# A change to a kernel

A Trainium2 kernel in raw Bass. Each change is traced through the code before it is run; then its result is given, and at the end why.

## The inputs

From the reference program:

~~~python
D_MODEL = 1024
BATCH = 1
SEQ = 512
DEPTH = 2
N_MIXERS = 2
EPS = 1e-6
NEG_INF = -1e30
HG_HEADS = 8
HG_DK = 128
HG_DV = D_MODEL // HG_HEADS
HG_CHUNK = 64
NSA_HEADS = 16
NSA_KV = 4
NSA_GROUP = NSA_HEADS // NSA_KV
NSA_HD = D_MODEL // NSA_HEADS
CMP_LEN = 32
CMP_STRIDE = 16
SEL_LEN = 64
SEL_TOPK = 16
WINDOW = 512
Q_BLOCK = 32
FORCED_SCORE = 1e4
D_FF = 2816
CONV_W = 3
DEPTH_2 = 1
FFN_RES_WEIGHT = 0.5
CONV_DIM = D_MODEL
CONV_K = 3
GLA_HEADS = 4
GLA_DK = D_MODEL // 2 // GLA_HEADS
GLA_DV = D_MODEL // GLA_HEADS
GLA_QK = GLA_HEADS * GLA_DK
GLA_V = GLA_HEADS * GLA_DV
GATE_RANK = 16
GATE_TAU = 16.0
CHUNK = 64
IN_SIZES = (CONV_DIM, CONV_DIM, CONV_DIM, GLA_QK, GLA_QK, GLA_V, GATE_RANK, GLA_V, D_MODEL, D_MODEL)
IN_COLS = sum(IN_SIZES)
SPLIT_POINTS = tuple(int(s) for s in np.cumsum(IN_SIZES)[:-1])
_drawn_inputs = setup_inputs
def setup_inputs(seed=0):
    out = dict(first_inputs(seed))
    for name, value in second_inputs(seed + 1).items():
        if name != "x":
            out[name + "_2"] = value
    return out
def setup_inputs(seed=0):
    import zlib
    import numpy as np
    out = dict(_drawn_inputs(seed))
    spreads = {}
    factors = {'norm_mix': 4.277,
     'norm_ffn': 4.864,
     'hg_gnorm': 8.0,
     'nsa_cmp_pe': 4.323,
     'ffn_conv_b': 7.454,
     'norm_ffn1_g_2': 5.104,
     'norm_mix_g_2': 2.9,
     'gate_b_2': 4.664,
     'gla_norm_g_2': 96.659,
     'norm_ffn2_g_2': 36.008,
     'final_norm_g_2': 20.286}
    for name, (base, spread) in spreads.items():
        noise = np.random.default_rng([zlib.crc32(name.encode()), seed]).standard_normal(out[name].shape)
        drawn = base * np.exp(spread * noise) if base else spread * noise
        out[name] = __import__('jax').numpy.asarray(drawn.astype(out[name].dtype))
    for name, factor in factors.items():
        out[name] = (out[name] * factor).astype(out[name].dtype)
    return out
~~~

## The kernel

This version passes the check below. Parts that the changes do not touch are left out, as marked.

~~~python
import numpy as np
import concourse.bass as bass
from concourse import mybir
from contextlib import ExitStack
ALU = mybir.AluOpType
ACT = mybir.ActivationFunctionType
F32 = mybir.dt.float32
F32R = mybir.dt.float32r
U32 = mybir.dt.uint32
AX = mybir.AxisListType
P = 128
T = 512
# ... lines 13 to 24 left out
NSA_HEADS, NSA_GROUPS, HD = 16, 4, 64
CMP_LEN, CMP_STRIDE = 32, 16
NCMP = (T - CMP_LEN) // CMP_STRIDE + 1
# ... lines 28 to 32 left out
COLS = {}
# ... lines 34 to 52 left out
    def up(self, *key):
        self.count += 1
        self.points[key] = self.count
        return self.sem
# ... lines 57 to 65 left out
    def wait_ge(self, sem, value):
        if value > self.seen.get(sem.name, 0):
            self.seen[sem.name] = value
            self.eng.wait_ge(sem, value)
# ... lines 70 to 86 left out
def stream_plan():
    ada = [[("a", "ada", (l, g, kp), UNIT) for g in range(12) for kp in range(4)] for l in range(2)]
    def fm(name, tiles):
        return [("w", name, (n,), UNIT) for n in tiles]
    def mix(main, extra):
        out, e = [], 0
        for i, u in enumerate(main):
            out.append(u)
            want = (i + 1) * len(extra) // len(main)
            out += extra[e:want]
            e = want
        return out
    def tm(name, groups):
        return [("w", name, (g, kp), UNIT) for g in groups for kp in range(4)]
    def down(name):
        return [("w", name, (n, k0), min(8, FT - k0) * P) for n in range(KT) for k0 in range(0, FT, 8)]
    def up(name):
        return fm(name, [t for j in range(FT) for t in (j, FT + j)])
    heads = [u for h in range(8) for name in ("hg_f", "hg_q", "hg_g") for u in fm(name, [h])]
    values = tm("hg_v", range(2))
    plan = ada[0][:16] + values[:4]
# ... lines 108 to 115 stand in the diff
    plan += fm("b_conv", [8 * s + i for i in range(8) for s in (1, 2, 0)])
    for i in range(8):
        plan += fm("b_ga", [i]) + fm("b_out_conv", [i])
    plan += fm("b_glr", [0])
    plan += tm("b_v", range(2))
    for h in range(4):
        plan += fm("b_k", [h]) + fm("b_q", [h]) + fm("b_r", [2 * h, 2 * h + 1])
    plan += fm("b_gb", range(8)) + fm("b_out_gla", range(8))
    plan += fm("b_o", range(8)) + up("bup2") + down("bdown2")
    return plan
PLACE = {0: 0, 1: 512, 3: 896, 2: 1024}
BANK_TILES, BANK_WIDTH = ((0,), (1, 3), (2,)), (512, 512, 256)
OFF_Q = [0, 128, 384, 768]
NSA_STEPS = [(pair, half, 4 * (2 * (pair // 4) + half) + pair % 4) for pair in range(8) for half in range(2)]
K_CHUNKS = [(k0, min(8, FT - k0)) for k0 in range(0, FT, 8)]
def build(nc, dram):
    plan = stream_plan()
    units = [u for u, entry in enumerate(plan) if entry[0] == "w"]
    n_w = len(units)
    with ExitStack() as ctx:
# ... lines 136 to 142 left out
        filled = mark("psum_filled")
# ... lines 144 to 148 left out
        nsa_act, nsa_vec, nsa_pool = mark("nsa_act"), mark("nsa_vec"), mark("nsa_pool")
# ... lines 150 to 198 left out
        def col(name, i=0, n=1):
            a, _ = COLS[name]
            return cols[:, a + i:a + i + n]
        place, emptied = {}, {}
        def bank(*key):
            return psum[place.get(key, 0)]
        def src_of(u):
            kind, name, index, n = plan[u]
# ... lines 207 to 228 left out
        hg_v = hg_take("v_tm", [P, 4, D])
# ... lines 230 to 259 left out
        v_tm = nsa_take("v", [P, 4, 8, HD])
# ... lines 261 to 263 left out
        kv_c = at("nsa_kv_c", shared, [P, 2, 4, T])
        cw1 = at("nsa_cw1", shared + 16 * KB, [P, 2, 16, HD])
        nsa_q = [nsa_take(f"q{i}", [P, T], F32R) for i in range(3)]
        bias_h = ada_acc
        dist = nsa_take("dist", [P, T])
        pc_t = nsa_take("pc_t", [P, T])
# ... lines 270 to 273 left out
        cw2 = nsa_take("cmp_w2", [HD, 2, HD])
        z = nsa_take("z", [HD, 2, 4, NCMP])
        pe_bias = nsa_take("pe_bias", [HD, 2])
        kc_hi = nsa_take("kc_hi", [P, 4, NC2], F32R)
        kc_lo = nsa_take("kc_lo", [P, 4, NC2], F32R)
        vc = nsa_take("vc", [NCMP, 4, HD])
# ... lines 280 to 308 left out
        first_of = {}
        for n, u in enumerate(units):
            first_of.setdefault(plan[u][1], n)
# ... lines 312 to 325 left out
        def tensor_program(e):
            w = Queue(e)
            walk = Walk()
            G, S, O = Ring(range(4)), Ring(range(4, 7)), Ring([7])
            holder = {}
            rest, mod_ring = [None], [S]
# ... lines 332 to 339 left out
            def fold(keep=0):
                while len(walk.sums) > keep:
                    l, g, a = walk.sums.pop(0)
                    begun = (l, g, 1) in ON_TENSOR
                    out = bank("mod", l, g)[:, 4:8] if begun else open_bank(mod_ring[0], "mod", l, g)
                    w.wait_ge(*ada_added(l, g, 3))
                    w.wait_ge(*constants("ones"))
                    for i in range(4):
                        m = e.matmul(out[:, i:i + 1], ada_acc[a][:, i * P:(i + 1) * P], ones[:, 0:1], start=True, stop=True)
                    m.then_inc(filled.up("mod", l, g), 1)
# ... lines 350 to 352 left out
            def step():
                kind, name, index, n = plan[walk.u]
# ... lines 355 to 358 left out
                elif index[2] == 0:
                    fold(keep=1)
# ... lines 361 to 363 left out
            def part_of_mod(u, l, g, kp):
# ... lines 365 to 367 left out
                for i in range(4):
                    for j in range(2):
                        m = e.matmul(out[:, i:i + 1], staged[u][:, j * T + i * P:j * T + (i + 1) * P],
                                     c_act[:, 2 * kp + j:2 * kp + j + 1], start=j == 0, stop=j == 1)
                m.then_inc(filled.up("mod_part", l, g, kp), 1)
            def take(*names):
                q = walk.taken
                follow(q + (len(names) if rest[0] is not None else 4))
                for i, n in enumerate(names):
                    assert plan[units[q + i]][1:3] == n, (plan[units[q + i]], n)
                walk.taken += len(names)
                return list(range(q, q + len(names)))
            def follow_ahead(n):
                for _ in range(2):
# ... lines 382 to 384 left out
            def multiply(outs, qs, tokens, src, ready, k0, nk, first, last, keys, between=None, w0=0):
                for i in range(nk):
                    k = k0 + i
                    ws = slice((w0 + i) * P, (w0 + i + 1) * P)
                    if between is not None and i == between[0]:
                        between[1]()
                    for out, q, key in zip(outs, qs, keys):
# ... lines 392 to 394 left out
                        x_hi, x_lo = (t[:, tokens] for t in src(k))
# ... lines 396 to 418 left out
            def products(norm, names, src=None, ready=None, folds=True):
                qs = take(*((n, (i,)) for n, i in names))
                outs = [open_bank(G, n, i) for n, i in names]
                if src is not None:
                    multiply(outs, qs, FULL, src, ready, 0, KT, True, True, names)
                elif rest[0] is not None:
                    rest[0] = None
                    firsts = [(*n, "half") for n in names]
                    multiply(outs, qs, HALVES[0], rows(h_hi, h_lo), h_made(norm, 0), 0, KT, True, True, firsts,
                             (1, lambda: means(norm, 1)))
                    follow_ahead(len(names))
                    multiply(outs, qs, HALVES[1], rows(h_hi, h_lo), h_made(norm, 1), 0, KT, True, True, names)
                    filled.also("h_read", norm)
                else:
                    between = None
                    if late_norm[0] is not None:
                        late_norm[0] = None
                        between = (4, lambda: means(norm, 2))
                    multiply(outs, qs, FULL, rows(h_hi, h_lo), h_made(norm, 1), 0, KT, True, True, names, between)
                    filled.also("h_read", norm)
                if folds:
                    fold()
            def token_products(norm, name, group):
                outs = [open_bank(G, name, group, tok) for tok in range(4)]
                for kp in range(4):
                    q, = take((name, (group, kp)))
                    hi, lo = w_hi[q % SPLIT_SLOTS], w_lo[q % SPLIT_SLOTS]
                    w.wait_ge(*weights_lo(q))
                    for tok in range(4):
                        c = slice(tok * P, (tok + 1) * P)
                        if kp == 0 and tok == 2 and rest[0] is not None:
                            rest[0] = None
                            means(norm, 1)
                            follow_ahead(1)
                        for j in range(2):
                            k = 2 * kp + j
                            ws = slice(j * T, (j + 1) * T)
                            w.wait_ge(*norm_vec("h", norm, k, 0 if tok < 2 else 1))
                            e.matmul(outs[tok], h_hi[:, k, c], hi[:, ws], start=k == 0, stop=False)
                            e.matmul(outs[tok], h_hi[:, k, c], lo[:, ws], start=False, stop=False)
                            m = e.matmul(outs[tok], h_lo[:, k, c], hi[:, ws], start=False, stop=k == KT - 1)
                        if kp == 3 or tok == 3:
                            m.then_inc(filled.up(name, group, tok) if kp == 3 else filled.up("part", q), 1)
                    filled.also("unit", q)
                    filled.also("h_read", norm)
                    fold()
            def add_to_x(s, src, ready, begin=0):
# ... lines 466 to 470 left out
                for n in range(begin, full):
                    out = open_bank(G, s.name, n)
                    for k0, nk in s.chunks:
                        q, = unit(n, (k0, nk))
                        whole = k0 + nk == end
                        multiply([out], [q], FULL, src, ready, k0, nk, k0 == 0, whole, [(s.name, n) if whole else ("part", q)])
                        fold()
# ... lines 478 to 482 left out
                for k0, nk in s.chunks[:-2]:
                    q, = unit(n, (k0, nk))
                    for half in range(2):
                        multiply([outs[half]], [q], HALVES[half], src, ready, k0, nk, k0 == 0, False, [("part", q)])
                    fold()
                late = s.chunks[-2:]
                qs = unit(n, *late)
                for half in range(2):
                    for i, ((k0, nk), q) in enumerate(zip(late, qs)):
                        whole = i == len(late) - 1
                        between = (4, lambda: means(s.norm, 0)) if half == 1 and i == 0 else None
                        multiply([outs[half]], [q], HALVES[half], src, ready, k0, nk, k0 == 0, whole,
                                 [(s.name, n, half) if whole else ("part", q)], between)
                rest[0] = s.norm
                if s.norm == LAST_NORM:
                    means(s.norm, 1)
            def ffn(f):
                up, down, conv, norm = FFNS[f]
                for j in range(FT):
                    products(norm, [(up, j), (up, FT + j)])
                add_to_x(down, rows(mid_hi, mid_lo), lambda k: ffn_vec("mid", f, k))
            while walk.u < 17:
                step()
                if walk.u in (4, 8):
                    fold()
# ... lines 508 to 514 left out
            fold()
# ... lines 516 to 519 left out
            def hg_product(name, h, folds=False):
# ... lines 521 to 524 left out
                if folds:
                    fold()
# ... lines 527 to 583 left out
                multiply([outs[n]], [qs[n]], FULL, rows(on_hi, on_lo), lambda k: hg_vec("split", k), k0, nk, k0 == 0, last,
                         [("hg_out", n) if last else ("part", qs[n], k0)], w0=k0)
            out_part(0, 0, 6)
            fold()
            mod_ring[0] = S
            hg_mean_of_squares(6)
            hg_scores(7)
            out_part(1, 0, 6)
            hg_states(7)
            out_part(2, 0, 6)
            hg_output(7)
            outs.append(open_bank(G, "hg_out", 3))
            out_part(3, 0, 6)
            hg_mean_of_squares(7)
            for n in range(4):
                out_part(n, 6, 1)
            for n in range(4):
# ... lines 601 to 606 stand in the diff
            out = open_bank(G, "nsa_gate", 0)[0:48, :]
            w.wait_ge(*weights_lo(q))
            for k in range(KT):
                ws = slice(48 * k, 48 * k + 48)
                e.matmul(out, hi[:, ws], h_hi[:, k, :], start=k == 0, stop=False)
                e.matmul(out, hi[:, ws], h_lo[:, k, :], start=False, stop=False)
# ... lines 613 to 626 stand in the diff
            for kv in range(2):
                for l in range(16):
                    m = e.matmul(out[0:HD, kv:kv + 1], cw1[:, kv, l, :], col("pe", 16 * kv + l), start=l == 0, stop=l == 15)
            m.then_inc(filled.up("pe"), 1)
            out = open_bank(S, "cmp")
            w.wait_ge(*nsa_act("kv_c", 3))
            w.wait_ge(*nsa_vec("kv_c", 3))
            for kv in range(2):
                to = out[0:HD, 4 * NCMP * kv:4 * NCMP * (kv + 1)].rearrange("p (g n) -> p g n", g=4)
                for l in range(16):
                    tokens = kv_c[:, kv, :, l:l + CMP_STRIDE * (NCMP - 1) + 1:CMP_STRIDE]
                    m = e.matmul(to, cw1[:, kv, l, :], tokens, start=l == 0, stop=l == 15)
            m.then_inc(filled.up("cmp"), 1)
            products(2, [("nsa_kv", 4)])
            out = open_bank(S, "kc")
            w.wait_ge(*nsa_act("z", 1))
            e.matmul(out[0:HD, 0:4 * NCMP], cw2[:, 0, :], z[:, 0, :, :].rearrange("p g n -> p (g n)"),
                     start=True, stop=True).then_inc(filled.up("kc"), 1)
            out = open_bank(S, "vc")
            for g in range(4):
                m = e.matmul(out[0:NCMP, HD * g:HD * g + HD], z[:, 1, g, :], cw2[:, 1, :], start=True, stop=True)
            m.then_inc(filled.up("vc"), 1)
            for i in (6, 5, 7):
                products(2, [("nsa_kv", i)])
            G3, HQ = Ring(range(3)), Ring([3])
            q_unit, q_out = [None], [None]
            def query_part(pair, k0, nk):
                if k0 == 0:
                    q_unit[0], = take(("nsa_q", (pair,)))
                    q_out[0] = open_bank(HQ, "nsa_q", pair)
                last = k0 + nk == KT
                multiply([q_out[0]], [q_unit[0]], FULL, rows(h_hi, h_lo), h_made(2, 1), k0, nk, k0 == 0, last,
                         [("nsa_q", pair) if last else ("part", q_unit[0], k0)], w0=k0)
                if last:
                    filled.also("h_read", 2)
            def compressed_scores(n):
# ... lines 663 to 666 left out
                for i in range(4):
                    to = out[:, NC2 * i:NC2 * (i + 1)]
                    lhs = nsa_q[n % 3][:, i * P:(i + 1) * P]
# ... lines 670 to 672 left out
            def branch_scores(n, br, i):
                pair, par, _ = NSA_STEPS[n]
                keys, wd = k2[pair // 4], (i + 1) * P
                out = open_bank(S, "s", n, br, i)
                lhs = nsa_q[n % 3][:, i * P:(i + 1) * P]
# ... lines 678 to 700 left out
            def branch_values(n, br):
# ... lines 702 to 707 left out
                for b, tiles in enumerate(BANK_TILES):
                    w.wait_ge(*nsa_act("pt", n, br, b))
                    for j in tiles:
                        wd, a = T - j * P, PLACE[j]
                        m = e.matmul(out[:, j * P:T], v_tm[:, j, 4 * br + g, :], probs_t[br][:, a:a + wd], start=br == 0 and j == 0,
                                     stop=br == 1 and j == 2)
                    m.then_inc(filled.up("val", n, br, b), 1)
            def compressed_values(n):
                w.wait_ge(*nsa_act("pc_t", n))
                w.wait_ge(*nsa_act("vc"))
                e.matmul(head_rows(n), vc[:, NSA_STEPS[n][2] // 4, :], pc_t[0:NCMP, :], start=False,
# ... lines 719 to 773 left out
            for i in range(8):
                products(5, [("b_conv", 8 + i)])
                products(5, [("b_conv", 16 + i)])
                products(5, [("b_conv", i)])
            for i in range(8):
                products(5, [("b_ga", i)])
                products(5, [("b_out_conv", i)], rows(c_hi, c_lo), lambda k: conv_vec("c", k))
            products(5, [("b_glr", 0)])
# ... lines 782 to 860 left out
            for i in range(8):
                products(5, [("b_out_gla", i)], rows(g_hi, g_lo), lambda k: gla_vec("split", k))
# ... lines 863 to 865 left out
        def scalar_program(e):
            w = Queue(e)
            walk = Walk()
            rest, late_norm = [None], [None]
            def step():
                kind, name, index, n = plan[walk.u]
                if kind == "w":
# ... lines 873 to 876 left out
                    e.activation(w_hi[q % SPLIT_SLOTS][:, 0:n], source[:, 0:n], ACT.Copy).then_inc(weights_hi.up(q), 1)
# ... lines 878 to 882 left out
            def take(n=1):
                split_to(walk.taken + (n if rest[0] is not None else 4))
                walk.taken += n
            def square(norm, k, half, tokens, weight=None):
                which = 0 if weight is None else 1
# ... lines 888 to 893 left out
                if weight is None:
# ... lines 895 to 918 left out
            def norm_tiles(norm, tiles, half, during=(), limit=SPLIT_SLOTS):
                tokens = FULL if half == 2 else HALVES[half]
                name, layer, which, two = NORMS[norm]
                for k in tiles:
                    v, hi = hl32[:, k, tokens], h_hi[:, k, tokens]
                    w.wait_ge(*norm_vec("value", norm, k, half))
                    if layer is None:
                        e.activation(hi, v, ACT.Copy).then_inc(norm_act.up("hi", norm, k, half), 1)
# ... lines 927 to 931 left out
            def finish_norm(n):
                norm, rest[0] = rest[0], None
                inverse_rms(norm, 1)
                norm_tiles(norm, range(6, KT), 0)
                norm_tiles(norm, range(KT), 1, during=(3, 5), limit=walk.taken - n + 4)
            def load_log_exp():
                e.preload_act_table_set("natural_log_exp_and_others")
            def gained(norm, k):
                w.wait_ge(*norm_vec("value", norm, k))
                e.activation(h_hi[:, k, :], hl32[:, k, :], ACT.Copy).then_inc(norm_act.up("hi", norm, k), 1)
            def add_to_x(s):
                for n in range(KT if s.norm in LATE else KT - 1):
                    for _ in s.chunks:
                        take()
                    square(s.norm, n, 0, FULL)
                    if s.weight is not None:
# ... lines 948 to 953 left out
                for _ in s.chunks[:-2]:
                    take()
                take(len(s.chunks[-2:]))
                for half in range(2):
# ... lines 958 to 960 left out
                    if s.weight is not None:
                        square(s.norm, KT - 1, half, HALVES[half], s.weight)
                rest[0] = s.norm
# ... lines 964 to 967 left out
            def ffn(f):
                up, down, conv, norm = FFNS[f]
                for j in range(FT):
                    if rest[0] is not None:
                        take(2)
                        finish_norm(2)
                    else:
                        take(2)
                    if late_norm[0] is not None:
# ... lines 977 to 979 left out
                    w.wait_ge(*ffn_vec("scaled" if conv is None else "conv", f, j))
                    e.activation(s, s, ACT.Silu).then_inc(ffn_act.up("silu", f, j), 1)
                    w.wait_ge(*ffn_vec("product", f, j))
                    e.activation(mid_hi[:, j, :], s, ACT.Copy).then_inc(ffn_act.up("mid", f, j), 1)
# ... lines 984 to 988 left out
            e.activation(lb[:, :], lb[:, :], ACT.Sigmoid).then_inc(start_act.up("lb"), 1)
# ... lines 990 to 997 left out
            for g in range(2):
                for kp in range(4):
                    take()
                for tok in range(4):
                    w.wait_ge(*filled("hg_v", g, tok))
                    e.activation(hg_v[:, tok, g * T:(g + 1) * T], bank("hg_v", g, tok), ACT.Copy).then_inc(hg_act.up("v", g, tok), 1)
                    emptied["hg_v", g, tok] = hg_act("v", g, tok)
            for h in range(10):
# ... lines 1006 to 1010 left out
                if 0 <= late < 8:
# ... lines 1012 to 1014 left out
                    e.activation(hg_g[late % 2][:, :], bank("hg_g", late), ACT.Sigmoid).then_inc(hg_act.up("g", late), 1)
                if h < 8:
# ... lines 1017 to 1020 left out
                    e.activation(f, bank("hg_f", h), ACT.Sigmoid).then_inc(hg_act.up("f", h), 1)
                    if h >= 1:
                        w.wait_ge(*hg_vec("weighed", h - 1))
                    e.activation(hg_kq[:, 0, :], bank("hg_f", h), ACT.Sigmoid, scale=-1.0).then_inc(hg_act.up("k", h), 1)
# ... lines 1025 to 1037 left out
                if 0 <= late < 8:
# ... lines 1039 to 1041 left out
                    e.activation(hg_kst[:, :, :].rearrange("p a b -> p (a b)"), bank("hg_kst", late),
                                 ACT.Copy).then_inc(hg_act.up("kst", late), 1)
# ... lines 1044 to 1061 left out
                    w.wait_ge(*filled("hg_q", h))
                    if h >= 1:
                        w.wait_ge(*hg_vec("weighed", h - 1))
                    e.activation(hg_kq[:, 1, :], bank("hg_q", h), ACT.Identity, scale=one_m_lb[:, h:h + 1]).then_inc(hg_act.up("q", h), 1)
                    emptied["hg_q", h] = hg_act("q", h)
                    w.wait_ge(*hg_vec("squares", h))
                    e.activation(squares, squares, ACT.Exp).then_inc(hg_act.up("squares", h), 1)
                if older >= 0:
                    w.wait_ge(*hg_vec("gated", older))
                    e.activation(on_hi[:, older, :], hg_g[older % 2][:, :], ACT.Copy).then_inc(hg_act.up("split", older), 1)
                if h < 8:
                    take()
                if 0 <= late < 8:
                    w.wait_ge(*filled("hg_o", late))
                    if late >= 1:
                        w.wait_ge(*filled("hg_mean", late - 1))
                    e.activation(hg_sq[:, :], bank("hg_o", late), ACT.Square).then_inc(hg_act.up("square", late), 1)
# ... lines 1079 to 1097 stand in the diff
                for par in range(2):
                    src = bank("nsa_kv", tile)[64 * par:64 * par + 64, :]
# ... lines 1100 to 1106 stand in the diff
                    w.wait_ge(*filled("nsa_kv", i))
                    src = bank("nsa_kv", i)[0:64, :]
# ... lines 1109 to 1115 stand in the diff
                if i == 3:
                    w.wait_ge(*filled("cmp"))
                    w.wait_ge(*nsa_vec("pe_bias"))
                    for kv in range(2):
                        a = kv * 4 * NCMP
                        e.activation(z[:, kv, :, :].rearrange("p g n -> p (g n)"), bank("cmp")[0:HD, a:a + 4 * NCMP],
                                     ACT.Silu, bias=pe_bias[:, kv:kv + 1]).then_inc(nsa_act.up("z", kv), 1)
                    emptied["cmp",] = nsa_act("z", 1)
                if i == 4:
                    src = bank("kc")[0:HD, 0:4 * NCMP].rearrange("p (g n) -> p g n", n=NCMP)
                    w.wait_ge(*filled("kc"))
                    w.wait_ge(*nsa_pool("kc_zero"))
                    for half in range(2):
                        e.activation(kc_hi[64 * half:64 * half + 64, :, 0:NCMP], src, ACT.Copy).then_inc(nsa_act.up("kc", half), 1)
                    w.wait_ge(*filled("vc"))
                    e.activation(vc[:, :, :].rearrange("p g d -> p (g d)"), bank("vc")[0:NCMP, 0:4 * HD], ACT.Copy).then_inc(nsa_act.up("vc"), 1)
                    emptied["vc",] = nsa_act("vc")
            def queries(pair):
                w.wait_ge(*filled("nsa_q", pair))
                for half in range(2):
# ... lines 1136 to 1138 left out
                    e.activation(nsa_q[n % 3][0:64, :], bank("nsa_q", pair)[64 * half:64 * half + 64, :], ACT.Copy).then_inc(nsa_act.up("q", n), 1)
            def branch_exp(n, br, i):
# ... lines 1141 to 1145 left out
                e.activation(dst, dst, ACT.Exp, scale=-1.0, bias=maxes[n % 2][:, 1 + br, i:i + 1],
                             accum_out=sums[n % 2][:, 1 + br, i:i + 1]).then_inc(nsa_act.up("exp", n, br, i), 1)
            def branch_copy(n, br):
                for b, wd in enumerate(BANK_WIDTH):
# ... lines 1150 to 1152 left out
                    e.activation(probs_t[br][:, 512 * b:512 * b + wd], bank("pt", n, br, b)[:, 0:wd],
                                 ACT.Copy).then_inc(nsa_act.up("pt", n, br, b), 1)
                    emptied["pt", n, br, b] = nsa_act("pt", n, br, b)
            def compressed_copy(n):
# ... lines 1157 to 1159 left out
                e.activation(pc_t[0:NCMP, :], bank("ct", n)[0:NCMP, :], ACT.Copy).then_inc(nsa_act.up("pc_t", n), 1)
                emptied["ct", n] = nsa_act("pc_t", n)
            def result(n):
                pair, half, _ = NSA_STEPS[n]
                at_ = slice(64 * half, 64 * half + 64)
                w.wait_ge(*filled("val", n, 1, 2))
                e.activation(no_tiles(pair)[0][at_, :], bank("no", n)[at_, :], ACT.Copy).then_inc(nsa_act.up("o", n), 1)
            take()
            queries(0)
            for n in range(18):
# ... lines 1170 to 1178 left out
                if n < 16:
# ... lines 1180 to 1182 left out
                    e.activation(cb, cb, ACT.Exp, scale=HD ** -0.5).then_inc(nsa_act.up("cexp", n), 1)
# ... lines 1184 to 1201 left out
            for i in range(8):
                for s in range(3):
                    take()
                    if rest[0] is not None:
                        finish_norm(1)
# ... lines 1207 to 1209 left out
                e.activation(conv_a[i % 3][:, :], bank("b_conv", 8 + i), ACT.Copy).then_inc(conv_act.up("cc", i), 1)
                emptied["b_conv", 8 + i] = conv_act("cc", i)
                w.wait_ge(*conv_vec("gated", i))
                e.activation(c_hi[:, i, :], conv_y[i % 3][:, :], ACT.Copy).then_inc(conv_act.up("c", i), 1)
            for i in range(8):
# ... lines 1215 to 1219 left out
                e.activation(a, bank("b_ga", i), ACT.Sigmoid).then_inc(conv_act.up("ga", i), 1)
# ... lines 1221 to 1223 left out
            e.activation(glr[:, :], bank("b_glr", 0)[0:16, :], ACT.Copy).then_inc(gla_act.up("glr"), 1)
            emptied["b_glr", 0] = gla_act("glr")
            def gla_values(g):
                for kp in range(4):
                    take()
                for tok in range(4):
                    w.wait_ge(*filled("b_v", g, tok))
                    e.activation(gla_v[:, tok, g * T:(g + 1) * T], bank("b_v", g, tok), ACT.Copy).then_inc(gla_act.up("v", g, tok), 1)
                    emptied["b_v", g, tok] = gla_act("v", g, tok)
            def key_queries(h, i):
# ... lines 1234 to 1237 left out
                e.activation(gla_kq[:, i, :], bank(name, h), ACT.Copy,
# ... lines 1239 to 1246 left out
            def keys_copy(h):
# ... lines 1248 to 1250 left out
                e.activation(gla_kst[:, :, :].rearrange("p a b -> p (a b)"), bank("gla_kst", h), ACT.Copy).then_inc(gla_act.up("kst", h), 1)
# ... lines 1252 to 1277 left out
            def gla_gate(r):
                w.wait_ge(*filled("b_r", r))
                w.wait_ge(*(gla_vec("split", r - 4) if r >= 4 else gla_vec("sum", r)))
                e.activation(gla_r[r % 4], bank("b_r", r), ACT.Sigmoid).then_inc(gla_act.up("r", r), 1)
            def result_high(h):
                for i in (2 * h, 2 * h + 1):
                    w.wait_ge(*gla_vec("gated", i))
                    e.activation(g_hi[:, i, :], gla_r[i % 4], ACT.Copy).then_inc(gla_act.up("split", i), 1)
            def second_gate(i):
# ... lines 1287 to 1291 left out
                e.activation(gla_gb[i], bank("b_gb", i), ACT.Sigmoid).then_inc(gla_act.up("gb", i), 1)
# ... lines 1293 to 1343 left out
            for i in range(8):
                take()
                w.wait_ge(*gla_vec("msum", i))
                e.activation(m_hi[:, i, :], gla_gb[i], ACT.Copy).then_inc(gla_act.up("merged", i), 1)
# ... lines 1348 to 1351 left out
        def vector_program(e):
            w = Queue(e)
            walk = Walk()
            rest, late_norm = [None], [None]
            def fold(keep=0):
                while len(walk.sums) > keep:
                    l, g = walk.sums.pop(0)
                    w.wait_ge(*filled("mod", l, g))
                    w.wait_ge(cols_landed, 16)
                    to, sums_at = mod[:, l, 4 * g:4 * g + 4], bank("mod", l, g)[:, 0:4]
                    if (l, g, 1) in ON_TENSOR:
                        e.tensor_reduce(to, bank("mod", l, g)[:, 0:8].rearrange("p (s i) -> p i s", i=4), AX.X,
                                        ALU.add).then_inc(mod_made.up("sum", l, g), 1)
                        w.wait_ge(*mod_made("sum", l, g))
                        sums_at = to
                    e.tensor_tensor(to, sums_at, col("ada_b", 48 * l + 4 * g, 4), ALU.add).then_inc(mod_made.up(l, g), 1)
                    emptied["mod", l, g] = mod_made(l, g)
            def step():
                kind, name, index, n = plan[walk.u]
# ... lines 1371 to 1380 left out
                else:
                    l, g, kp = index
                    if kp == 0:
                        fold(keep=1)
# ... lines 1385 to 1388 left out
                    for j in quarters:
                        k = 2 * kp + j
                        ws = source[:, j * T:(j + 1) * T]
                        if k == 0:
# ... lines 1393 to 1395 left out
                            e.tensor_scalar(acc, ws, c_act[:, 0:1], None, ALU.mult).then_inc(ada_added.up(l, g, kp, "first"), 1)
                            w.wait_ge(*ada_added(l, g, kp, "first"))
                        else:
                            key = (l, g, kp) if j == 1 else (l, g, kp, "first")
                            if kp > 0 and j == 0:
                                w.wait_ge(*ada_added(l, g, kp - 2 if (l, g, kp - 1) in ON_TENSOR else kp - 1))
# ... lines 1402 to 1405 left out
                    if kp == 3:
# ... lines 1407 to 1411 left out
            def take(n=1):
                split_to(walk.taken + (n if rest[0] is not None else 4))
                walk.taken += n
            def residual(s, n, half, tokens):
                key = (s.name, n) if half is None else (s.name, n, half)
# ... lines 1417 to 1424 left out
                if half is None:
                    norm_vec.also("x", s.norm, n, 1)
            def norm_gain(norm):
                name, layer, which, two = NORMS[norm]
                if layer is None:
# ... lines 1430 to 1445 left out
            def norm_tiles(norm, tiles, half, g, during=(), limit=SPLIT_SLOTS):
# ... lines 1447 to 1463 left out
                for k in tiles:
# ... lines 1465 to 1468 left out
                    if layer is None:
# ... lines 1470 to 1479 left out
            def finish_norm(n):
                norm, rest[0] = rest[0], None
                two = NORMS[norm][3]
                if two:
                    variance(norm, 1)
                g = col(NORMS[norm][0], 0, 8) if NORMS[norm][1] is None else gain[:, :]
                norm_tiles(norm, range(6, KT), 0, g)
                norm_tiles(norm, range(KT), 1, g, during=(3, 5), limit=walk.taken - n + 4)
# ... lines 1488 to 1509 left out
            def add_to_x(s):
                for n in range(KT if s.norm in LATE else KT - 1):
                    for _ in s.chunks:
                        take()
                        fold()
# ... lines 1515 to 1520 left out
                for _ in s.chunks[:-2]:
                    take()
                    fold()
# ... lines 1524 to 1541 left out
                rest[0] = s.norm
            def causal_conv(mk, key, done, out, source, wts, bias=None):
                if bias is None:
# ... lines 1545 to 1553 left out
            def ffn(f):
                up, down, conv, norm = FFNS[f]
                for j in range(FT):
                    if rest[0] is not None:
                        take(2)
                        finish_norm(2)
                    else:
                        take(2)
                    fold()
                    s = act_sb[j % 3][:, :]
                    if conv is not None:
# ... lines 1565 to 1571 left out
                    else:
                        if late_norm[0] is not None:
# ... lines 1574 to 1599 left out
            fold()
# ... lines 1601 to 1603 left out
            for g in range(2):
                for kp in range(4):
                    take()
                    fold()
            for h in range(10):
# ... lines 1609 to 1633 left out
                fold()
# ... lines 1635 to 1663 left out
                if 0 <= late < 8:
                    dec, src = hg_dec[late % 2], bank("hg_states", late)
# ... lines 1666 to 1669 left out
                    e.tensor_copy(hg_st[:, 0, :], src[:, 0:P]).then_inc(hg_vec.up("state", late, 0), 1)
                    w.wait_ge(*hg_vec("state", late, 0))
                    e.scalar_tensor_tensor(out=hg_st[:, 1, :], in0=hg_st[:, 0, :], scalar=dec[:, 1:2], in1=src[:, P:2 * P], op0=ALU.mult,
                                           op1=ALU.add).then_inc(hg_vec.up("state", late, 1), 1)
                    w.wait_ge(*hg_vec("state", late, 1))
                    e.scalar_tensor_tensor(out=hg_st[:, 2, :], in0=hg_st[:, 1, :], scalar=dec[:, 2:3], in1=src[:, 2 * P:3 * P], op0=ALU.mult,
# ... lines 1676 to 1680 left out
                    w.wait_ge(*hg_act("k", h))
                    w.wait_ge(*hg_act("q", h))
                    e.tensor_tensor(hg_e[:, 0:2, :], hg_e[:, 0:2, :], kq, ALU.mult).then_inc(hg_vec.up("weigh_diagonal", h), 1)
                    w.wait_ge(*hg_act("ks", h))
                    w.wait_ge(*hg_act("qi", h))
                    inter = hg_e[:, 5:8, :][:, 0:2 + h % 2:1 + h % 2, :]
                    e.tensor_tensor(inter, inter, kq, ALU.mult).then_inc(hg_vec.up("weigh_inter", h), 1)
                    w.wait_ge(*hg_act("squares", h))
                    for i, half in enumerate(HG_SQUARES):
                        to = halves_of(hg_e, (2 + i) * T, (2 + i) * T, 2 * half)
                        e.tensor_tensor(to, to, halves_of(hg_kq, 0, T, 2 * half), ALU.mult).then_inc(hg_vec.up("weighed", h), 1)
                if older >= 0:
                    w.wait_ge(*hg_act("split", older))
                    e.tensor_tensor(on_lo[:, older, :], hg_g[older % 2][:, :], on_hi[:, older, :].bitcast(F32),
                                    ALU.subtract).then_inc(hg_vec.up("split", older), 1)
                if h < 8:
# ... lines 1697 to 1708 stand in the diff
                    src = bank("nsa_kv", tile)[64 * par:64 * par + 64, :]
                    w.wait_ge(*nsa_act("keys", tile, par))
                    for half in range(2):
                        at_ = slice(64 * half, 64 * half + 64)
                        e.tensor_tensor(keys[at_, par, br, 1, :], src, keys[at_, par, br, 0, :].bitcast(F32),
# ... lines 1714 to 1720 stand in the diff
                    w.wait_ge(*filled("nsa_kv", i))
# ... lines 1722 to 1731 stand in the diff
                    e.tensor_scalar(g0, g0, valid0[:, 0:1], None, ALU.mult).then_inc(nsa_vec.up("gate"), 1)
                if i == 3:
                    w.wait_ge(*filled("pe"))
                    e.tensor_copy(pe_bias[:, :], bank("pe")[0:HD, 0:2]).then_inc(nsa_vec.up("pe_bias"), 1)
                    emptied["pe",] = nsa_vec("pe_bias")
                if i == 4:
                    src = bank("kc")[0:HD, 0:4 * NCMP].rearrange("p (g n) -> p g n", n=NCMP)
                    w.wait_ge(*nsa_act("kc", 1))
                    for half in range(2):
                        at_ = slice(64 * half, 64 * half + 64)
                        e.tensor_tensor(kc_lo[at_, :, 0:NCMP], src, kc_hi[at_, :, 0:NCMP].bitcast(F32),
                                        ALU.subtract).then_inc(nsa_vec.up("kc", half), 1)
                    emptied["kc",] = nsa_vec("kc", 1)
            scale = HD ** -0.5
            def queries(pair):
                for half in range(2):
                    n = 2 * pair + half
                    q = nsa_q[n % 3]
                    w.wait_ge(*nsa_act("q", n))
                    e.tensor_tensor(q[64:P, :], bank("nsa_q", pair)[64 * half:64 * half + 64, :], q[0:64, :].bitcast(F32),
                                    ALU.subtract).then_inc(nsa_vec.up("q", n), 1)
                emptied["nsa_q", pair] = nsa_vec("q", 2 * pair + 1)
            def branch_max(n, br, i):
                wd = (i + 1) * P
                dst, src = probs[(2 * n + br) % 3][:, OFF_Q[i]:OFF_Q[i] + wd], bank("s", n, br, i)[:, 0:wd]
# ... lines 1757 to 1763 left out
                e.tensor_tensor_reduce(dst, src, bias_h[n % 2][:, 384 - P * i:T], -scale, 3.0e38, ALU.add, ALU.min,
                                       maxes[n % 2][:, 1 + br, i:i + 1]).then_inc(nsa_vec.up("max", n, br, i), 1)
                emptied["s", n, br, i] = nsa_vec("max", n, br, i)
            def factors(n):
                cb, sm = pc[n % 2][:, :, :], sums[n % 2]
                w.wait_ge(*nsa_act("cexp", n))
# ... lines 1770 to 1774 left out
                w.wait_ge(*nsa_act("exp", n, 1, 3))
# ... lines 1776 to 1803 left out
            def result(n):
                pair, half, _ = NSA_STEPS[n]
                at_ = slice(64 * half, 64 * half + 64)
                hi, lo = no_tiles(pair)
                w.wait_ge(*nsa_act("o", n))
# ... lines 1809 to 1839 left out
            for i in range(8):
                for s in range(3):
                    take()
                    if rest[0] is not None:
                        finish_norm(1)
# ... lines 1845 to 1920 left out
            def state_chain(h):
# ... lines 1922 to 1926 left out
                for c in range(3):
                    src = bank("gla_states", h, c // 2)[:, 256 * (c % 2):256 * (c % 2) + 256]
                    key = ("states", h) if c == 2 else ("state", h, c)
                    if c == 0:
                        e.tensor_copy(gla_st[:, 0, :], src).then_inc(gla_vec.up(*key), 1)
                    else:
                        w.wait_ge(*gla_vec("state", h, c - 1))
                        e.scalar_tensor_tensor(out=gla_st[:, c, :], in0=gla_st[:, c - 1, :], scalar=dec[:, c:c + 1], in1=src,
# ... lines 1935 to 2005 left out
        def gpsimd_program(e):
# ... lines 2007 to 2061 left out
            scale = HD ** -0.5
# ... lines 2063 to 2087 left out
            e.memset(r[:, :, 0:1], 0.0).then_inc(gla_pool.up("const"), 1)
            w.wait_ge(*gla_vec("mask"))
            e.memset(gla_sc[:, :, :], 0.0).then_inc(gla_pool.up("sc_zero"), 1)
            square_sums_of(6)
            square_sums_of(7)
        def sync_program(e):
            w = Queue(e)
            done = [0]
            def load_to(u1):
                for u in range(done[0], min(u1, len(plan))):
                    if u not in STAGED and ring_at(u) >= RAW_SLOTS:
                        b = u - RAW_SLOTS
                        kind, name, index, n = plan[b]
                        w.wait_ge(*(weights_lo("raw", b) if kind == "w" else ada_added(*index)))
                    e.dma_start(raw_of(u)[:, 0:plan[u][3]], src_of(u)).then_inc(landed(u)[0], 16)
                done[0] = max(done[0], min(u1, len(plan)))
            e.dma_start(cols[:, 0:NCOLS], dram["cols"]).then_inc(cols_landed, 16)
# ... lines 2105 to 2111 stand in the diff
            load_to(units[first_of["b_glr"]] + 4)
            w.wait_ge(*filled("b_out_conv", 7))
            e.dma_start(gup[:, :], dram["gate_w_up"]).then_inc(gup_landed, 16)
            load_to(len(plan))
            for half in range(2):
                tokens = HALVES[half]
                for k in (3, 7):
                    w.wait_ge(*norm_vec("out", k, half))
                    e.dma_start(dram["out"][:, k - 3:k + 1, tokens], x[:, k - 3:k + 1, tokens]).then_inc(out_stored, 16)
            w.wait_ge(out_stored, 16 * 4)
        for program in (tensor_program, scalar_program, vector_program, gpsimd_program, sync_program):
            program(Dry())
        for m in marks:
            m.settle()
        block = ctx.enter_context(nc.Block())
        @block.tensor
        def _(eng):
            tensor_program(eng)
        @block.scalar
        def _(eng):
            scalar_program(eng)
        @block.vector
        def _(eng):
            vector_program(eng)
        @block.gpsimd
        def _(eng):
            gpsimd_program(eng)
        @block.sync
        def _(eng):
            sync_program(eng)
def _tiles(w, cols=None):
    w = w if cols is None else w[:, cols]
# ... lines 2144 to 2150 left out
def kernel(**inputs):
# ... lines 2152 to 2156 left out
    q_cols = np.concatenate([np.arange(HD * h, HD * h + HD) for h in order])
# ... lines 2158 to 2161 left out
    pe = a["nsa_cmp_pe"][0].reshape(2, 2, 16, HD).transpose(1, 3, 0, 2).reshape(P, 32)
# ... lines 2163 to 2174 left out
    arrays = {
# ... lines 2176 to 2180 left out
        "nsa_q": _tiles(nsa, q_cols), "nsa_kv": _tiles(nsa, kv_cols), "nsa_v": _wide(nsa[:, v_cols]),
        "nsa_gate": np.ascontiguousarray(nsa[:, 2560:2608].reshape(8, P, 48).transpose(1, 0, 2)).reshape(1, P, 8 * 48),
        "nsa_out": _tiles(a["nsa_w_out"][0][q_cols, :]),
        "cmp_w1": np.ascontiguousarray(a["nsa_cmp_w1"][0].reshape(2, 2, 16, HD, HD).transpose(1, 3, 0, 2, 4)).reshape(P, 2, 16, HD),
# ... lines 2185 to 2203 left out
~~~

## The check

Each version is built for the chip and then run in the instruction-level simulator with its race detector on. The run must end, and the outputs must be finite and agree with the reference within bounds. A version can fail by a data race, a semaphore race, a deadlock, NaN or inf, wrong values, a read of memory that it has not written, or a refusal by the build. The simulator fills memory that was never written with NaN and refuses most reads of bytes that still belong to an earlier tile. The race detector takes semaphore waits and drains, with what follows from them, as order. Queue order serves between TensorE's matmuls and transposes, except in the row-tile case below; on another engine it does not order a compute instruction's write after an earlier compute instruction's read, whatever the distance. It also counts as data races, when nothing orders them, two engines on one PSUM bank and 32-partition quadrant, reads included; two matmuls from different row tiles of one tiling mode into one bank and quadrant; and two Pool instructions in which different Q7 cores both read or both write the same 16 partitions, the cores being counted from each operand's start partition. A wait on an engine's compute instruction covers its earlier compute instructions. Most reads of SBUF or PSUM bytes last written under another tensor's name are refused, padding included.

## Change 1, to the kernel above

~~~diff
--- before.py
+++ after.py
@@ -108,8 +108,8 @@
     plan += mix(values[4:], ada[0][16:22]) + mix(heads, ada[0][22:40]) + fm("hg_out", range(8))
     ffn0 = up("up0") + down("down0")
     plan += mix(ffn0[:-8], ada[0][40:] + ada[1]) + ffn0[-8:]
-    plan += tm("nsa_v", range(1)) + [("w", "nsa_gate", (0,), 8 * 48)]
-    plan += fm("nsa_kv", (0, 1, 2, 3, 4, 6, 5, 7)) + fm("nsa_q", range(8))
+    plan += fm("nsa_kv", (0, 1)) + tm("nsa_v", range(1)) + [("w", "nsa_gate", (0,), 8 * 48)]
+    plan += fm("nsa_kv", (2, 3, 4, 6, 5, 7)) + fm("nsa_q", range(8))
     plan += fm("nsa_out", range(8))
     plan += up("up1") + down("down1")
     plan += up("bup1") + down("bdown1")
@@ -601,6 +601,7 @@
                 out_part(n, 7, 1)
             add_to_x(HG_OUT, rows(on_hi, on_lo), lambda k: hg_vec("split", k), begin=4)
             ffn(0)
+            products(2, [("nsa_kv", 0), ("nsa_kv", 1)])
             token_products(2, "nsa_v", 0)
             q, = take(("nsa_gate", (0,)))
             hi, lo = w_hi[q % SPLIT_SLOTS], w_lo[q % SPLIT_SLOTS]
@@ -613,14 +614,13 @@
                 m = e.matmul(out, lo[:, ws], h_hi[:, k, :], start=False, stop=k == KT - 1)
             m.then_inc(filled.up("nsa_gate", 0), 1)
             filled.also("unit", q)
-            products(2, [("nsa_kv", 0)])
+            products(2, [("nsa_kv", 2)])
             out = open_bank(S, "gate_t")
             w.wait_ge(*nsa_act("gate_rows"))
             for tok in range(4):
                 m = e.transpose(out[:, 48 * tok:48 * tok + 48], pc_t[0:48, tok * P:(tok + 1) * P], ident[0:48, 0:48])
             m.then_inc(filled.up("gate_t"), 1)
-            for i in (1, 2, 3):
-                products(2, [("nsa_kv", i)])
+            products(2, [("nsa_kv", 3)])
             out = open_bank(S, "pe")
             w.wait_ge(cmp_landed, 32)
             w.wait_ge(cols_landed, 16)
@@ -1079,19 +1079,20 @@
             load_log_exp()
             add_to_x(HG_OUT)
             ffn(0)
-            for kp in range(4):
+            take(2)
+            finish_norm(2)
+            def values_and_gate():
+                for kp in range(4):
+                    take()
+                for tok in range(4):
+                    src = bank("nsa_v", 0, tok).rearrange("p (g d) -> p g d", d=HD)
+                    w.wait_ge(*filled("nsa_v", 0, tok))
+                    e.activation(v_tm[:, tok, :, :], src, ACT.Copy).then_inc(nsa_act.up("v", tok), 1)
+                    emptied["nsa_v", 0, tok] = nsa_act("v", tok)
                 take()
-                if rest[0] is not None:
-                    finish_norm(1)
-            for tok in range(4):
-                src = bank("nsa_v", 0, tok).rearrange("p (g d) -> p g d", d=HD)
-                w.wait_ge(*filled("nsa_v", 0, tok))
-                e.activation(v_tm[:, tok, :, :], src, ACT.Copy).then_inc(nsa_act.up("v", tok), 1)
-                emptied["nsa_v", 0, tok] = nsa_act("v", tok)
-            take()
-            w.wait_ge(*filled("nsa_gate", 0))
-            e.activation(pc_t[0:48, :], bank("nsa_gate", 0)[0:48, :], ACT.Sigmoid).then_inc(nsa_act.up("gate_rows"), 1)
-            emptied["nsa_gate", 0] = nsa_act("gate_rows")
+                w.wait_ge(*filled("nsa_gate", 0))
+                e.activation(pc_t[0:48, :], bank("nsa_gate", 0)[0:48, :], ACT.Sigmoid).then_inc(nsa_act.up("gate_rows"), 1)
+                emptied["nsa_gate", 0] = nsa_act("gate_rows")
             def stack_keys(tile):
                 keys, br = k2[tile % 2], (tile - 4) // 2
                 w.wait_ge(*filled("nsa_kv", tile))
@@ -1100,7 +1101,10 @@
                     for half in range(2):
                         e.activation(keys[64 * half:64 * half + 64, par, br, 0, :], src, ACT.Copy).then_inc(nsa_act.up("keys", tile, par), 1)
             for i in (0, 1, 2, 3, 4, 6, 5, 7):
-                take()
+                if i == 2:
+                    values_and_gate()
+                if i >= 2:
+                    take()
                 if i >= 4:
                     stack_keys(i)
                 else:
@@ -1109,7 +1113,7 @@
                     for half in range(2):
                         to = kv_c[64 * half:64 * half + 64, i // 2, 2 * (i % 2), 0:T - 16 * half]
                         e.activation(to, src[:, 16 * half:T], ACT.Copy).then_inc(nsa_act.up("kv_c", i), 1)
-                if i == 0:
+                if i == 2:
                     w.wait_ge(*filled("gate_t"))
                     e.activation(gate[:, :, :].rearrange("p a b -> p (a b)"), bank("gate_t")[:, 0:192], ACT.Copy).then_inc(nsa_act.up("gate"), 1)
                     emptied["gate_t",] = nsa_act("gate")
@@ -1697,12 +1701,9 @@
                     take()
             add_to_x(HG_OUT)
             ffn(0)
-            for kp in range(4):
-                take()
-                if rest[0] is not None:
-                    finish_norm(1)
-                fold()
-            take()
+            take(2)
+            finish_norm(2)
+            fold()
             def stack_keys(tile):
                 keys, br = k2[tile % 2], (tile - 4) // 2
                 for par in range(2):
@@ -1714,7 +1715,11 @@
                                         ALU.subtract).then_inc(nsa_vec.up("keys", tile), 1)
                 emptied["nsa_kv", tile] = nsa_vec("keys", tile)
             for i in (0, 1, 2, 3, 4, 6, 5, 7):
-                take()
+                if i == 2:
+                    for _ in range(5):
+                        take()
+                if i >= 2:
+                    take()
                 if i >= 4:
                     stack_keys(i)
                 else:
@@ -1722,10 +1727,11 @@
                     src = bank("nsa_kv", i)[64:P, :]
                     for half in range(2):
                         to = kv_c[64 * half:64 * half + 64, i // 2, 2 * (i % 2) + 1, 0:T - 16 * half]
+                        if half:
+                            w.wait_ge(*nsa_act("kv_c", i))
                         e.tensor_copy(to, src[:, 16 * half:T]).then_inc(nsa_vec.up("kv_c", i), 1)
-                    w.wait_ge(*nsa_act("kv_c", i))
                     emptied["nsa_kv", i] = nsa_vec("kv_c", i)
-                if i == 0:
+                if i == 2:
                     g0 = gate[:, 0, :].rearrange("p (h b) -> p h b", b=3)[:, :, 0:1]
                     w.wait_ge(*nsa_act("gate"))
                     w.wait_ge(*nsa_pool("valid"))
@@ -2105,7 +2111,7 @@
             load_to(6)
             for i in range(2):
                 e.dma_start(x[:, 4 * i:4 * i + 4, :], dram["x"][:, 4 * i:4 * i + 4, :]).then_inc(x_landed[i], 16)
-            load_to(units[first_of["nsa_v"]] + 4)
+            load_to(units[first_of["nsa_kv"]] + 4)
             w.wait_ge(*filled("down0", KT - 1, 1))
             e.dma_start(cw1[:, :, :, :], dram["cmp_w1"]).then_inc(cmp_landed, 16)
             e.dma_start(cw2[:, :, :], dram["cmp_w2"]).then_inc(cmp_landed, 16)
~~~

### Trace

1. Hunks in order.
- Plan: `nsa_kv` 0 and 1 move ahead of the four `nsa_v` units and `nsa_gate`; 2,3,4,6,5,7 follow.
- Tensor: `products(2, [("nsa_kv", 0), ("nsa_kv", 1)])` comes first after `ffn(0)`; kv 2 is issued before `gate_t`, kv 3 after it. G and S rings, `filled`.
- Scalar: `take(2)`, `finish_norm(2)`, copies of kv 0 and 1, then `values_and_gate()` at i == 2; the `gate` copy moves from i == 0 to i == 2.
- Vector: same takes; the `nsa_act("kv_c", i)` wait moves ahead of the half 1 copy; gate scaling moves to i == 2.
- Sync: the load bound names `nsa_kv` in place of `nsa_v`.

2. Do all walkers agree on the unit order? Let F be the first unit of the block. The plan gives kv0=F, kv1=F+1, v=F+2..F+5, gate=F+6, kv2=F+7, kv3=F+8, kv4=F+9, kv6, kv5, kv7=F+12. Tensor takes two names, four `("nsa_v", (0, kp))`, the gate, then kv2, kv3, 4, 6, 5, 7. That matches, and the assertion in `take` would expose a difference. Scalar takes 2+4+1+6=13. Vector takes 2+5+6=13. The total before was 4+1+8=13, so `nsa_q` starts at the same unit.

3. Is `finish_norm(2)` safe without its old guard? `rest[0]` must hold a norm. For a norm in `LATE`, `add_to_x` finishes every n whole, and no key with a half exists. The sync program waits on `filled("down0", KT - 1, 1)`, which is the split key, so the norm after `down0` is not late. `rest[0] = s.norm` then runs on tensor, scalar and vector. Tensor clears it in the first `products`, and `token_products` afterwards finds None and issues no second `means(norm, 1)`.

4. Could the half-wise start block? Tensor runs both outputs on `HALVES[0]` with `means(norm, 1)` after k=0, then `HALVES[1]`. Scalar and vector do `take(2)`, then `finish_norm(2)`. Its limit is `walk.taken - n + 4` = F+2-2+4 = F+4, so kv0, kv1, v0 and v1 are split at most. This is the sequence `ffn` uses at j=0 with two names: same arguments, same `follow_ahead(2)`. The first-half keys become `("nsa_kv", 0, "half")`, distinct from the final keys. Each half is a complete accumulation group before the second half's start flag clears the bank's bits. The Trainium skill's PSUM page says that such a clear leaves the data in place, so the first half survives.

5. G banks: call kv0's bank p0. Then kv0=p0, kv1=p1, v tok 0..3 = p2,p3,p0,p1, gate=p2, kv2=p3, kv3=p0, kv4=p1, kv6=p2, kv5=p3, kv7=p0. `token_products` opens all four banks before its first take, so tok 2 needs kv0 emptied and tok 3 needs kv1 emptied. Do the readers reach those points without `nsa_v`? Scalar performs i=0 and i=1 with no take, waiting only on `filled("nsa_kv", i)`. Vector waits on the same plus `nsa_act("kv_c", i)`. Neither needs v or the gate, so there is no cycle.

6. Does `emptied["nsa_kv", i] = nsa_vec("kv_c", i)` cover the scalar reads? `up` keeps the latest count for a key, so the point is vector's half 1 copy. That copy is now issued after the wait on `nsa_act("kv_c", i)`, itself the count of scalar's second copy. Tensor waiting for vector half 1 therefore also waits for both scalar reads. With the wait in its old place, after the increments, the new p0 and p1 reuse would not have been covered. The moved wait matters here, and it stands in the right place.

7. Scalar and vector read one kv bank together: scalar takes rows 0:64 and vector rows 64:128, quadrants 0–1 against 2–3. The skill's PSUM page says that different quadrants of one bank may be accessed at once. In `kv_c` scalar writes plane `2 * (i % 2)`, vector plane `2 * (i % 2) + 1`, so they are disjoint.

8. Is `kv_c` written too early over FFN data at `shared`? The first write waits on `filled("nsa_kv", 0)`. That matmul follows every `down0` matmul on TensorE and waits for all of h in norm 2, both halves and k up to 7. The last scalar and vector norm work is therefore complete, with the activation buffers before it. The layout lines are left out. Waiting through `nsa_v` had added only later work, none of it on older buffers in the printed lines.

9. Middle of the split sequence. At i == 2 vector has taken F+2; five takes and one more reach `split_to(F+11)`. The highest unit is F+10. `SPLIT_SLOTS` is in a left-out line, but the lookahead of four needs at least four slots. With four, the slot's former unit is F+6, the gate, which precedes kv2. Its matmuls need v tok 0 emptied for p2, and scalar does that after its fourth v take, having split to F+8 at most; F+8-4=F+4 is v kp=2, filled without any v copy. No circular wait follows. Weights for v kp=2 (F+4) are split by the first take after the kv 1 copies, on both engines.

10. Gate chain. Tensor: gate matmuls, kv2 on p3 (waits for the v tok 1 copy), then `nsa_act("gate_rows")`, transpose, kv3 on p0. Scalar: v copies, gate sigmoid, take, kv2 copies, `filled("gate_t")`, gate copy. Scalar's wait comes after everything tensor needs. Vector at i == 2 waits for scalar's `gate` after its own kv2 copies, and scalar needed nothing of those. Then kv3, `pe`, and `cmp`, whose waits on `kv_c` 3 cover planes 0..2 too. S opens `gate_t`, `pe`, `cmp` in the old order.

11. Reuse at the end: kv5 on p3 waits for kv2's vector half 1, kv7 on p0 for kv3's. kv4 on p1 waits for v tok 3's scalar copy, and kv6 on p2 for `gate_rows`. The ring still advances 13 places, so its final phase is the former one.

12. Sync: `units[first_of["nsa_kv"]] + 4` is numerically the position that `nsa_v` had. It loads F..F+3, exactly the limit in step 4, before the wait on `down0`. Later units come from subsequent load calls. The cw1 and cw2 waits do not change.

13. Folds dropped on vector: every ada unit is mixed in before the last eight `ffn0` units, so the sums are folded during `down0`; one `fold()` remains. Semaphore producers are unchanged per mark: scalar alone counts `nsa_act`, vector alone `nsa_vec`. No new instruction form or buffer appears.

14. Weighing: no fault was found. The riskiest new access is `nsa_v` tok 2 and 3 overwriting the banks of kv 0 and 1 while scalar might still read them; `w.wait_ge(*nsa_act("kv_c", i))` before the half 1 copy closes it. Remaining doubt lies in the left-out pool program and layout. The forecast is a pass.

Verdict before the run: it passes the check (chance of passing: 88 in 100).

### Result

The version passed the check.

## Why change 1 passed

A near version failed with a data race:

~~~text
PsumBankConflict: PSUM bank conflict (core 0): PE WRITE(bank3) and the earlier Activation READ(bank3) both use PSUM bank 3, partitions 0-31, and nothing orders them: the earlier instruction is Activation instruction #390 and engine PE is only synchronized with Activation instructions through #388.
Prior Instruction I-14458 : ACT Activation out=[dt.float32@nsa_kv_c_134_set+263168:[[4096, 64], [1, 496]]] in=[dt.float32@bank3_set+16:[[512, 64], [1, 496]], 0, 1, 0] func=ActivationFunctionType.Copy  update:S[nsa_act]++1
[cut]
~~~

From that version to this one:

~~~diff
--- before.py
+++ after.py
@@ -1728,6 +1728,7 @@
                     for half in range(2):
                         to = kv_c[64 * half:64 * half + 64, i // 2, 2 * (i % 2) + 1, 0:T - 16 * half]
+                        if half:
+                            w.wait_ge(*nsa_act("kv_c", i))
                         e.tensor_copy(to, src[:, 16 * half:T]).then_inc(nsa_vec.up("kv_c", i), 1)
-                    w.wait_ge(*nsa_act("kv_c", i))
                     emptied["nsa_kv", i] = nsa_vec("kv_c", i)
                 if i == 2:
~~~

`nsa_kv` 0 and 1 now precede `nsa_v`. With the ring of four, `nsa_v` tokens 2 and 3 take over their banks. TensorE opens those banks on `emptied["nsa_kv", i] = nsa_vec("kv_c", i)`, a count set by vector's second copy. The code puts `w.wait_ge(*nsa_act("kv_c", i))` before that copy, so the count also implies both scalar reads.

In the near version the wait for kv 1 followed the increment that TensorE waits on, so that count did not cover scalar's reads of kv 1. The late wait for kv 0 still stood before vector's kv 1 copies, so the kv 1 count did cover scalar's reads of kv 0. Its message shows this: the Activation read `bank3_set+16` with 496 columns is a half 1 copy. Its output offset 263168 is 64 rows of 4096 plus 1024, which is plane 2 of kv 0, so i = 1. The later PE write is likely `nsa_v` token 3. PE was synchronized only through #388, while the read is #390.

The kernel before the change also had the late wait. There kv 0 to 3 gave their banks to kv 4, 6, 5 and 7, all issued after TensorE's `w.wait_ge(*nsa_act("kv_c", 3))` for `cmp`, which covered every scalar read. Now kv 2 and 3 still have that cover, but kv 0 and 1 do not.

The rule is the checker's, shown by the message. The skill's PSUM page also makes a TensorE write against a ScalarE read of one bank and quadrant a collision.

On a chip. No chip run of this version is shown, and a pass in the simulator leaves that open.

The trace in hindsight. The forecast was right. Step 6 decided it, on the banks laid out in step 5, and it also predicted the near version's failure: with the late wait the reuse "would not have been covered". Recounted: 2+4+1+6 = 13 units and 13 ring places, the limit F+4, and F+10 as the highest unit split at i == 2 all hold. Step 6 overstates one point: with the late wait only the reuse of p1 was uncovered. `token_products` opens all four banks before its first matmul, so it also waits on vector's kv 1 count, which follows the late wait for kv 0; the message agrees, since PE was synchronized through #388, the read just before the two of kv 1. Step 8 rested partly on the left-out layout and step 9 on the left-out `SPLIT_SLOTS`; the pass settles these doubts for the simulator only.

To carry over. When products are reordered over a small PSUM ring, find each bank's next writer and check that the semaphore count it waits on is incremented after a wait covering every other engine's reads of that bank, or that the writer's engine is otherwise ordered after those reads, as by TensorE's earlier wait for `cmp`; a wait placed after the increment adds nothing to that count, only to later ones.
